# A change to a kernel

A Trainium2 kernel in Tile. Each change is traced through the code before it is run; then its result is given, and at the end why.

## The inputs

From the reference program:

~~~python
D_MODEL = 1024
BATCH = 1
SEQ = 1024
DEPTH = 1
CTX_LEN = 256
GRID_W = 64
D_MIX = 1024
HEAD_DIM = 64
N_Q_HEADS = 8
N_KV_HEADS = 2
Q_PER_KV = N_Q_HEADS // N_KV_HEADS
D_ATTN = N_Q_HEADS * HEAD_DIM
D_KV = N_KV_HEADS * HEAD_DIM
N_GM_GROUPS = 8
GM_GROUP_DIM = 64
D_GM = N_GM_GROUPS * GM_GROUP_DIM
CHUNK = 128
Q_BLOCK = 128
D_IN = D_ATTN + 2 * D_KV + 2 * D_GM
ROPE_THETA = 10000.0
N_EXPERTS = 16
CAPACITY_FACTOR = 2
EXPERT_FF = 2048
EPS = 1e-6
kernel_name = "hybrid_gqa_gmlp_ecmoe_dit_layer"
_drawn_inputs = setup_inputs
def setup_inputs(seed: int = 0) -> dict:
    key = jax.random.key(seed)
    ks = jax.random.split(key, 21)
    f32 = jnp.float32
    L = DEPTH
    def nrm(k, shape, s):
        return jax.random.normal(k, shape, f32) * s
    return {
        "x": nrm(ks[0], (BATCH, SEQ, D_MODEL), 1.0),
        "c": nrm(ks[1], (BATCH, D_MODEL), 1.0),
        "ctx": nrm(ks[2], (BATCH, CTX_LEN, D_MODEL), 1.0),
        "c_ctx": nrm(ks[3], (D_MODEL,), 1.0),
        "w_mod": nrm(ks[4], (L, D_MODEL, 6 * D_MODEL), D_MODEL ** -0.5),
        "b_mod": nrm(ks[5], (L, 6 * D_MODEL), 0.02),
        "g_mix": 1.0 + nrm(ks[6], (L, D_MODEL), 0.02),
        "g_ffn": 1.0 + nrm(ks[7], (L, D_MODEL), 0.02),
        "w_in": nrm(ks[8], (L, D_MODEL, D_IN), D_MODEL ** -0.5),
        "q_gain": 1.0 + nrm(ks[9], (L, HEAD_DIM), 0.02),
        "k_gain": 1.0 + nrm(ks[10], (L, HEAD_DIM), 0.02),
        "v_gain": 1.0 + nrm(ks[11], (L, D_GM), 0.02),
        "w_s": nrm(ks[12], (L, N_GM_GROUPS, CHUNK, CHUNK), CHUNK ** -0.5),
        "b_s": 1.0 + nrm(ks[13], (L, N_GM_GROUPS, CHUNK), 0.02),
        "w_out": nrm(ks[14], (L, D_MIX, D_MODEL), D_MIX ** -0.5),
        "w_router": nrm(ks[15], (L, D_MODEL, N_EXPERTS), D_MODEL ** -0.5),
        "w1": nrm(ks[16], (L, N_EXPERTS, D_MODEL, EXPERT_FF), D_MODEL ** -0.5),
        "w3": nrm(ks[17], (L, N_EXPERTS, D_MODEL, EXPERT_FF), D_MODEL ** -0.5),
        "w2": nrm(ks[18], (L, N_EXPERTS, EXPERT_FF, D_MODEL), EXPERT_FF ** -0.5),
        "g_final": 1.0 + nrm(ks[19], (D_MODEL,), 0.02),
    }
def setup_inputs(seed=0):
    import zlib
    import numpy as np
    out = dict(_drawn_inputs(seed))
    spreads = {}
    factors = {'ctx': 4.481,
     'g_mix': 2.947,
     'g_ffn': 2.778,
     'q_gain': 8.0,
     'k_gain': 8.0,
     'v_gain': 4.111,
     'b_s': 3.405,
     'g_final': 2.832}
    for name, (base, spread) in spreads.items():
        noise = np.random.default_rng([zlib.crc32(name.encode()), seed]).standard_normal(out[name].shape)
        drawn = base * np.exp(spread * noise) if base else spread * noise
        out[name] = __import__('jax').numpy.asarray(drawn.astype(out[name].dtype))
    for name, factor in factors.items():
        out[name] = (out[name] * factor).astype(out[name].dtype)
    return out
~~~

## The kernel

This version passes the check below. Parts that the changes do not touch are left out, as marked.

~~~python
from contextlib import ExitStack
from itertools import chain
import concourse.bass as bass
import concourse.tile as tile
from concourse import mybir
from concourse._compat import with_exitstack
F32 = mybir.dt.float32
F32R = mybir.dt.float32r
BF = mybir.dt.bfloat16
I32 = mybir.dt.int32
AF = mybir.ActivationFunctionType
OP = mybir.AluOpType
AX = mybir.AxisListType
PSUM = bass.MemoryType.PSUM
P = 128
D = 1024
S = 1024
CTX = 256
NT = S // P
NC = CTX // P
NK = NT + NC
DJ = D // P
HD = 64
NQ = 8
NKV = 2
QPK = NQ // NKV
NE = 16
CAP = 128
FF = 2048
EPS = 1e-6
BIG = 4096.0
def rows(ap, r0, nr, c0, nc_):
    w = ap.shape[-1]
    return bass.AP(tensor=ap.tensor, offset=ap.offset + r0 * w + c0,
                   ap=[[w, P], [P * w, nr // P], [1, nc_]])
def bcast(ap, n):
    return bass.AP(tensor=ap.tensor, offset=ap.offset, ap=[[0, P], [1, n]])
@with_exitstack
def layer(ctx: ExitStack, tc: tile.TileContext, a, out, dbg=None):
    nc = tc.nc
    dbg = dbg or {}
    def pool(name, bufs=1, side=None, **kw):
        return tc.alloc_tile_pool(name=name, bufs=bufs, side=side, reuse_waits="tile", **kw)
    acc = tc.dram_tile([S, D], F32, name="acc")
    xn2d = tc.dram_tile([S, D], F32, name="xn2d")
    consts = pool("consts")
    rawp = pool("rawp", 2, side="right")
    whl = pool("whl", 6, side="right")
    def w_pair():
        return [[whl.tile([P, 2, 512], F32R, name=n) for n in ("whi", "wlo")] for _ in range(2)]
    def w_part(pair, jj):
        return [w[:, jj % 2, :] for w in pair[jj // 2]]
    ident = consts.tile([P, P], F32, name="ident")
# ... lines 54 to 56 left out
    sel4 = consts.tile([4, 2], F32, name="sel4")
    nc.vector.tensor_add(sel4, ident[:4, 0:2], ident[:4, 2:4])
    mhalf = consts.tile([P, 20], F32, name="mhalf")
    nc.vector.memset(mhalf, -0.5)
    junk = consts.tile([P, 1], F32, name="junk")
    onec = consts.tile([P, 1], F32, name="onec")
    nc.vector.memset(onec, 1.0)
    def rsqrt_mean(dst, ss, n, w):
        nc.vector.tensor_scalar(dst, ss, 1.0 / n, EPS, op0=OP.mult, op1=OP.add)
        nc.gpsimd.tensor_tensor(dst, dst, mhalf[:, :w], op=OP.pow)
    NV = 32 + 48 + 8
    colv = consts.tile([P, NV], F32, name="colv")
    csil = consts.tile([P, DJ, 2], F32, name="csil")
    c4 = consts.tile([P, DJ, 4], F32R, name="c4")
    modc = consts.tile([P, 16, 2], F32, name="modc")
    modl = consts.tile([P, 32], F32, name="modl")
    B1, B2 = modc[:, 0:8, :], modl[:, 8:16]
    G1 = consts.tile([P, DJ, 2], F32, name="G1")
    G2 = consts.tile([P, DJ], F32, name="G2")
    wr = consts.tile([P, DJ, NE], F32, name="wr")
    brow = consts.tile([P, NE], F32, name="brow")
    affs = consts.tile([P, NT, NE], F32, name="affs")
    gate = consts.tile([P, NE], F32, name="gate")
    idx = consts.tile([P, NE], I32, name="idx")
    mixp = pool("mixp")
    HA = [mixp.tile([P, 2, DJ, P], F32R, name=f"H{i}") for i in range(2)]
    gms = pool("gms")
    def gm_tile(dt):
        return gms.tile([P, 4096], dt, name="gm")
    kvp = pool("kvp")
    K1 = kvp.tile([P, NKV, NK * P], F32R, name="K1")
    V = kvp.tile([P, NK * NKV, HD], F32, name="V")
    cosG, sinG = (kvp.tile([P, NT, 2, 32], F32, name=n) for n in ("cosG", "sinG"))
    QD = [kvp.tile([P, NQ, 2, HD], F32, name="qd")]
    pa = pool("pa", 1)
    HL = [kvp.tile([P, 4, DJ, P], F32R, name="HL0")]
    def h1_tiles(dt):
        return [kvp.tile([P, 4, DJ, P], dt, name=n) for n in ("HL1", "HH1")]
    def h_part(w, t):
        return (HA[t // 2][:, t % 2] if t < 4 else HH1[:, t - 4]) if w == 0 else HL[t // 4][:, t % 4]
# ... lines 97 to 100 left out
    vecs = xs.tile([NV, P], F32, name="vecs")
    nc.scalar.activation(csil[:, 0, 0:1], onec, AF.Silu)
    for r0, n, src in ((0, 8, "c"), (8, 8, "c_ctx")):
        nc.sync.dma_start(vecs[r0:r0 + n], a[src].rearrange("(r p) -> r p", p=P))
    pv = psA.tile([P, 512], F32, name="tp", bufs=3)
# ... lines 106 to 108 left out
    nc.vector.tensor_sub(c4[:, :, 2:4], csil, c4[:, :, 0:2].bitcast(F32))
    def split_to(hi, lo, src, eng=None):
        nc.scalar.copy(hi, src)
        (eng or nc.vector).tensor_tensor(lo, src, hi.bitcast(F32), op=OP.subtract)
    XS = {}
    gm4 = gm_tile(F32)
    def x_load(kt):
        XS[kt] = gm4[:, (kt - 4) * D:(kt - 3) * D] if 4 <= kt < 8 else xs.tile(
            [P, D], F32, name="x", bufs=4)
        nc.sync.dma_start(XS[kt], a["x"][kt * P:(kt + 1) * P, :] if kt < NT else
                          a["ctx"][(kt - NT) * P:(kt - NT + 1) * P, :])
    def x_prep(kt):
        x = XS[kt]
        jk = xs.tile([P, D], BF, name="jk")
        r = xs.tile([P, 1], F32, name="r", bufs=3)
        nc.scalar.activation(jk, x, AF.Square, accum_out=r)
        rsqrt_mean(r, r, D, 1)
        yield
        nc.vector.tensor_scalar(x, x, r, None, op0=OP.mult)
        yield
    def x_steps(kts):
        gs = [x_prep(kt) for kt in kts]
        next(gs[0])
        for g, g2 in zip(gs, gs[1:] + [iter(())]):
            next(g2, None)
            yield
            next(g)
            yield
    def modulate(g, n, j):
        i = 1 if g == 2 else 0
        pt = psA.tile([P, 512], F32, name="tp", bufs=3)[:, :n * P]
        for t in range(n):
            nc.tensor.transpose(pt[:, t * P:(t + 1) * P], XS[g * 4 + t][:, j * P:(j + 1) * P], ident)
        h = xs.tile([P, 512], F32, name="h", bufs=2)[:, :n * P]
        pv, hv = (w.rearrange("p (t c) -> p t c", t=n) for w in (pt, h))
        parts = [(slice(0, 2), HA[0]), (slice(2, 4), HA[1])] if g == 0 else [(slice(0, n), HH1 if g == 1 else HHC)]
        for t, hi in parts:
            nc.scalar.activation(hi[:, :, j, :], pv[:, t], AF.Identity, scale=G1[:, j, i:i + 1], bias=B1[:, j, i:i + 1])
        nc.vector.tensor_scalar(h, pt, G1[:, j, i:i + 1], B1[:, j, i:i + 1], op0=OP.mult, op1=OP.add)
        for t, hi in parts:
            nc.vector.tensor_sub(HL[g][:, t, j, :], hv[:, t], hi[:, :, j, :].bitcast(F32))
    def kv_group(g, side, steps):
        n = 2 if g == 2 else 4
        ps = [psA.tile([P, 512], F32, name="pj", bufs=4) for _ in range(n)]
# ... lines 153 to 169 left out
    pm1 = psA.tile([P, 512], F32, name="pk", bufs=1)[:, :32].rearrange("p (b i) -> p b i", i=2)
    wraw = [rawp.tile([P, 4, 512], F32, name="raw") for _ in range(2)]
# ... lines 172 to 174 left out
    wraw += [rawp.tile([P, 4, 512], F32, name="raw") for _ in range(2)]
    CB = (2, 3, 0, 1)
    def mod_load(n):
        nc.sync.dma_start(wraw[n], rows(a["w_mod"], n % 2 * 512, 512, CB[n // 2] * 512, 512))
    def mod_rows(n):
        jh = n % 2
        if jh == 0:
            XS["pr"] = psA.tile([P, 512], F32, name="pj", bufs=4)
        pr = XS["pr"]
        pair = w_pair()
        for h in range(2):
            split_to(*pair[h], wraw[n][:, h * 2:h * 2 + 2, :])
        for jj in range(4):
# ... lines 188 to 191 left out
    def mod_columns(n, pr):
        mr = xs.tile([P, 512], F32, name="h", bufs=2)[:4]
        nc.vector.tensor_copy(mr, pr[:4, :])
        for b in range(4):
            nc.tensor.matmul(pm1[:, CB[n] * 4 + b, :], mr[:, b * P:(b + 1) * P], sel4, start=True, stop=True)
    for n in range(2):
        mod_load(n)
    for r0, nr, src in ((16, 8, "g_mix"), (24, 8, "g_ffn"), (32, 48, "b_mod"), (80, 8, "b_s")):
# ... lines 200 to 207 left out
    pr = None
    for n in range(8):
        mod_rows(n)
        if n == 2:
            pv = psA.tile([P, 512], F32, name="tp", bufs=3)
# ... lines 213 to 217 left out
        pr = XS["pr"]
# ... lines 219 to 240 left out
    wraw = [rawp.tile([P, 4, 512], F32, name="raw") for _ in range(2)]
    wb = [w_pair() for _ in range(2)]
    for jh in range(2):
        nc.sync.dma_start(wraw[jh], rows(a["w_in"], jh * 512, 512, c0, 512))
    def w_steps():
        for jh in range(2):
            for jj in range(4):
                split_to(*w_part(wb[jh], jj), wraw[jh][:, jj, :], nc.gpsimd)
                yield
    wkv = [[w.rearrange("p a b -> p (a b)").rearrange("p (j c) -> p j c", j=4) for w in h] for h in wkv]
    cosT, sinT = (pa.tile([P, NT, 32], F32, name=n) for n in ("cosT", "sinT"))
    qgb = pa.tile([P, 2, 32], F32, name="qgb")
    kgb = pa.tile([P, HD], F32, name="kgb")
    vgb = pa.tile([P, 512], F32, name="vgb")
    wsT = pa.tile([P, 8, P], F32, name="wsT")
    kraw = pa.tile([P, NK, NKV, HD], F32, name="kraw")
# ... lines 257 to 264 left out
    HHC = gmc[:, 0]
# ... lines 266 to 273 left out
    wsr = pq_.tile([P, 8, P], F32, name="kr")
    nc.sync.dma_start(wsr, a["w_s"].rearrange("g i j -> i g j"))
    NS = 3 * NT
    C0 = (768 + 512, 768, 0)
    plan = {}
    def at(s, k, f, *args):
        plan.setdefault((s, k), []).append((f, args))
    wst = [wb, [None, None], [None, None]]
    wrest = rawp.tile([P, 4, 512], F32, name="raw")
    def w_load(n, jh, jj):
        r0 = jh * 512 + jj * P
        nc.sync.dma_start(wrest[:, jj, :], a["w_in"][r0:r0 + P, C0[n]:C0[n] + 512])
    def w_split(n, jh, jj):
        if jj == 0:
            wst[n][jh] = w_pair()
        split_to(*w_part(wst[n][jh], jj), wrest[:, jj, :], nc.vector if jh and jj % 2 == 0 else nc.gpsimd)
    for n in (1, 2):
        s0 = (n - 1) * NT
        for jj in range(4):
# ... lines 293 to 296 left out
    wg = rawp.tile([P, 4, 512], F32, name="raw")
    gs = {}
    def g_load(n):
        if n < 64:
            cb, j = divmod(n, DJ)
            nc.sync.dma_start(wg[:, n % 4, :], a["w_mod"][j * P:(j + 1) * P, 2048 + cb * 512:2560 + cb * 512])
    def g_unit(n):
        cb, j = divmod(n, DJ)
        if n < 64:
            if j == 0:
                gs[cb] = pq_.tile([P, 512], F32, name="g", bufs=2)
# ... lines 308 to 312 left out
        if j == 2 and cb:
            gs["pm"] = psA.tile([P, 512], F32, name="pk", bufs=1)
# ... lines 315 to 330 left out
    def k_norm(step):
        kv = kraw.rearrange("p t g d -> p (t g) d")
        if step == 0:
            ks["big"] = pq_.tile([P, NK, NKV, HD], F32, name="big")
            ks["ss"] = pq_.tile([P, NK * NKV], F32, name="kss")
# ... lines 336 to 344 left out
        if step == 4:
            ks["kr"] = pq_.tile([P, NT, NKV * 2, 32], F32, name="kr")
# ... lines 347 to 359 left out
    def k_pair(t2, step):
        if step == 0:
            kd = ks["kd"] = pq_.tile([P, 2, NKV, 2, HD], F32, name="vp")
# ... lines 363 to 366 left out
        if step == 1:
            pk = psA.tile([P, 512], F32, name="tp", bufs=3)
# ... lines 369 to 383 left out
    def ws_transposed():
        for h in range(2):
            pw = psA.tile([P, 512], F32, name="tp", bufs=3)
            for g in range(4):
                nc.tensor.transpose(pw[:, g * P:(g + 1) * P], wsr[:, h * 4 + g, :], ident)
            nc.scalar.copy(wsT[:, h * 4:h * 4 + 4, :], pw.rearrange("p (g i) -> p g i", g=4))
    at(0, 7, ws_transposed)
    ps = {}
    vst = {}
    def v_norm(t):
        vg = vst[t] = pq_.tile([P, 512], F32, name="vv", bufs=2)
        nc.scalar.activation(vg, ps[t], AF.Gelu)
        sq = pq_.tile([P, 512], BF, name="jk")
        r = vst["r", t] = pq_.tile([P, 1], F32, name="r", bufs=2)
        nc.scalar.activation(sq, vg, AF.Square, accum_out=r)
        rsqrt_mean(r, r, 512, 1)
    def v_gain(t):
        if t % 2 == 0:
            vst["vp"] = pq_.tile([P, 8, 2, 64], F32, name="vp")
        nc.vector.scalar_tensor_tensor(vst["vp"][:, :, t % 2, :], vst[t].rearrange("p (g d) -> p g d", g=8),
                                       vst["r", t], vgb.rearrange("p (g d) -> p g d", g=8), op0=OP.mult, op1=OP.mult)
    def v_mix(t, hf):
        pm = vst["pm", hf] = psA.tile([P, 512], F32, name="tp", bufs=3).rearrange("p (g s d) -> p g s d", g=4, s=2)
        for gg in range(4):
            nc.tensor.matmul(pm[:, gg], wsT[:, hf * 4 + gg, :], vst["vp"][:, hf * 4 + gg], start=True, stop=True)
    def v_bias(t, hf):
        for s_ in range(2):
            nc.vector.tensor_tensor(
                gmall[t + s_].rearrange("p (g d) -> p g d", g=8)[:, hf * 4:hf * 4 + 4, :], vst["pm", hf][:, :, s_, :],
                bsc[:, hf * 4:hf * 4 + 4].unsqueeze(2).to_broadcast([P, 4, 64]), op=OP.add)
# ... lines 414 to 422 left out
    def u_gate(s):
        u = pq_.tile([P, 512], F32, name="vv", bufs=2)
        nc.scalar.activation(u, ps[s], AF.Gelu)
        nc.gpsimd.tensor_tensor(gmall[s - NT], gmall[s - NT], u, op=OP.mult)
# ... lines 427 to 429 left out
    def q_tables():
        g = qgb[:, None].to_broadcast([P, NT, 2, 32])
        nc.gpsimd.tensor_tensor(cosG, cosT.unsqueeze(2).to_broadcast([P, NT, 2, 32]), g, op=OP.mult)
        nc.gpsimd.tensor_tensor(sinG, sinT.unsqueeze(2).to_broadcast([P, NT, 2, 32]), g, op=OP.mult)
    at(14, 7, q_tables)
    qst = {}
    def q_norm(t):
        if t == 0:
            qst["tmp"] = pq_.tile([P, NK, NKV, HD], F32, name="big").rearrange("p t g d -> p (t g d)")
        sq = qst["tmp"][:, :512]
        nc.scalar.activation(sq, ps[2 * NT + t], AF.Square)
        ss = qst["ss", t] = kvp.tile([P, NQ], F32, name="ss", bufs=2)
        nc.vector.tensor_reduce(out=ss, in_=sq.rearrange("p (h d) -> p h d", h=NQ), axis=AX.X, op=OP.add)
        rsqrt_mean(ss, ss, HD, NQ)
    def q_gain(t):
        if t < NT - 1:
            qn = pq_.tile([P, NQ, HD], F32, name="vv", bufs=2)
        else:
            qn = pb_.tile([P, 512], F32, name="pf", bufs=4).rearrange("p (h d) -> p h d", h=NQ)
# ... lines 449 to 457 left out
    def q_rotate(t):
        qn = qst[t]
        xv = qn.rearrange("p h (s i) -> p h s i", s=2)
        if t % 4 == 0:
            w = mixp.tile([P, 2048], F32, name=f"H{t // 4}")
            qall.extend(w[:, i * 512:(i + 1) * 512] for i in range(4))
        dv = qall[t].rearrange("p (h s i) -> p h s i", h=NQ, s=2)
        ts = qst["tmp"][:, 512:1024] if t < NT - 1 else pb_.tile([P, 512], F32, name="pf", bufs=4)
# ... lines 466 to 478 left out
    def small_loads():
        nc.sync.dma_start(qgb.rearrange("p s i -> p (s i)"), bcast(a["q_gain"], HD))
        nc.sync.dma_start(wr, a["w_router"].rearrange("(j p) e -> p j e", p=P))
# ... lines 482 to 484 left out
    QAB = [[hflat[0][:, 2560:3072], hflat[0][:, 3072:3584]], [hflat[0][:, 3584:], hflat[1][:, 3584:]]]
    VH, VL = (hflat[i][:, :(1 + 2 * NK * NKV) * HD] for i in (1, 2))
    def k_second(g):
        nc.scalar.copy(K2[:HD, g], K1[:HD, g])
    def k_ones():
        nc.gpsimd.memset(K2[HD:].bitcast(F32), 1.0 / HD)
    def exp_table():
        nc.scalar.activation(junk, onec, AF.Exp)
    def v_ones():
        for w, val in ((VH, 1.0), (VL, 0.0)):
            w = w.rearrange("p (b d) -> p b d", d=HD)
            nc.gpsimd.memset(w[:, ::2, :].bitcast(F32), val)
    def v_split():
        hi, lo = (w.rearrange("p (b d) -> p b d", d=HD)[:, 1::2, :] for w in (VH, VL))
        split_to(hi, lo, V)
# ... lines 500 to 505 left out
    HORD = (0, 2, 1, 3)
    U = {}
    def head(u, psum, tags):
        ptile = lambda k: psum.tile([P, 512], F32, name=tags[k][0], bufs=tags[k][1])
# ... lines 510 to 520 left out
        QA, QB = QAB[0][u % 2], QAB[1][u % 2]
# ... lines 522 to 524 left out
        mx = kvp.tile([P, QPK, 3], F32, name="mx", bufs=2)
# ... lines 526 to 542 left out
        m4 = kvp.tile([P, QPK], F32, name="m4", bufs=2)
# ... lines 544 to 552 left out
    def head0(n):
        for _ in range(n):
            next(h0, None)
# ... lines 556 to 558 left out
    for s in range(NS):
        n, t = divmod(s, NT)
        p = ps[s] = psA.tile([P, 512], F32, name="pj", bufs=4)
# ... lines 562 to 570 left out
        for f, args in plan[sk]:
# ... lines 572 to 579 left out
    psA.release()
    def dump(name, tl):
        if name in dbg:
            nc.gpsimd.dma_start(dbg[name], tl)
    psB = pool("psB", 1, space=PSUM)
    gtp = pool("gtp", side="right")
    gt1b = pb_.tile([P, D], F32, name="gt1b")
    gt2b = gtp.tile([P, D], F32, name="gt2b")
    def gates():
        nc.vector.scalar_tensor_tensor(G2, modl[:, 16:24], 1.0, gffnc, op0=OP.add, op1=OP.mult)
        pr = psB.tile([P, 512], F32, name="tp", bufs=2)
# ... lines 591 to 594 left out
        nc.vector.tensor_tensor(wr, wr, G2.unsqueeze(2).to_broadcast([P, DJ, NE]), op=OP.mult)
        yield
        for c0, dst in ((0, gt1b), (24, gt2b)):
            for hf in range(2):
                pb = psB.tile([P, 512], F32, name="tp", bufs=2)
# ... lines 600 to 604 left out
    def scores(u, kt):
        QA, QB = U[u]
        g = u % NKV
        pst = psB.tile([P, 512], F32, name="st", bufs=2)
        nc.tensor.matmul(pst, K1[:, g, kt * P:(kt + 1) * P], QA, start=True, stop=False)
        nc.tensor.matmul(pst, K2[:, g, kt * P:(kt + 1) * P], QB, start=False, stop=True)
        pf = pb_.tile([P, 512], F32, name="pf", bufs=4)
        nc.scalar.activation(pf, pst, AF.Exp, scale=HD ** -0.5)
        ph = pb_.tile([P, 512], F32R, name="ph", bufs=LAG + 1)
# ... lines 614 to 617 left out
        pl = pb_.tile([P, 512], F32R, name="pl", bufs=LAG + 1)
        (nc.vector if kt in PL_DVE else nc.gpsimd).tensor_tensor(pl, pf, ph.bitcast(F32), op=OP.subtract)
        return ph, pl
    def values(u, k, ph, pl):
        t, g = divmod(u, NKV)
        if k == 0:
            U["po", u] = psB.tile([P, 512], F32, name="po", bufs=2)
# ... lines 625 to 631 left out
        if k == NK - 1:
            del U["po", u], U[u]
            rec = pb_.tile([P, 256], F32, name="rec", bufs=1)
# ... lines 635 to 641 left out
    def w_out(cb, jh, later=None):
        raw = rawp.tile([P, 4, 512], F32, name="raw")
# ... lines 644 to 646 left out
        for jj in range(4):
# ... lines 648 to 656 left out
    NU = NT * NKV
    LAG = 4
    PL_DVE = (2, 6)
# ... lines 660 to 687 left out
    rt = pool("rt", side="right")
    psC = pool("psC", 1, space=PSUM)
    pc_ = pool("pc", 1)
    w4 = [raw4.tile([P, 4, 512], F32R, name="raw") for _ in range(2)]
    wob[1][1] = [[w[:, h * 2:h * 2 + 2, :] for w in w4] for h in range(2)]
    for jj in range(4):
        split_to(*w_part(wob[1][1], jj), wlast[0][:, jj, :])
    upper = pc_.tile([P, P], BF, name="upper")
# ... lines 696 to 698 left out
    ones_bf = pc_.tile([P, P], BF, name="ones_bf")
    nc.vector.memset(ones_bf, 1.0)
    slots = rt.tile([P, CAP], F32, name="slots")
    nc.gpsimd.iota(slots, pattern=[[1, CAP]], base=-int(BIG), channel_multiplier=0,
                   allow_small_or_imprecise_dtypes=True)
    info = rt.tile([P, NT, NE, 5], BF, name="info")
    pos = rt.tile([P, NT, NE], F32, name="pos")
    for t in range(NT):
        nc.vector.memset(info[:, t, :, 0:1], float(t))
    pio = pc_.tile([P, 1], F32, name="pio")
    nc.gpsimd.iota(pio, pattern=[[0, 1]], base=0, channel_multiplier=1, allow_small_or_imprecise_dtypes=True)
    nc.vector.tensor_copy(info[:, :, :, 1], pio[:, :, None].to_broadcast([P, NT, NE]))
    def cleaners(x, n):
        d = n // 2
        while d:
            y = pc_.tile([NE, CAP], F32, name="bit", bufs=4)
            xv, yv = (v.rearrange("e (b s d) -> e b s d", s=2, d=d) for v in (x, y))
            nc.vector.tensor_tensor(yv[:, :, 0, :], xv[:, :, 0, :], xv[:, :, 1, :], op=OP.max)
            nc.vector.tensor_tensor(yv[:, :, 1, :], xv[:, :, 0, :], xv[:, :, 1, :], op=OP.min)
            x = y
            d //= 2
            yield
        return x
    TOP = {}
    def sort_chunk(t, src):
        h = CAP // 2
        l = pc_.tile([NE, CAP], F32, name="l", bufs=2)
# ... lines 726 to 734 left out
        x = pc_.tile([NE, CAP], F32, name="bit", bufs=4)
# ... lines 736 to 739 left out
        if 0 < t < NT - 1:
            y = pc_.tile([NE, CAP], F32, name="bit", bufs=4)
# ... lines 742 to 744 left out
        if t < NT - 1:
            y = pc_.tile([NE, CAP], F32, name="top", bufs=2)
# ... lines 747 to 750 left out
    def c_load(t):
        xr = pc_.tile([P, D], F32, name="xr", bufs=3)
        nc.sync.dma_start(xr, a["x"][t * P:(t + 1) * P, :])
        mh = pc_.tile([P, DJ, P], F32R, name="mh", bufs=2)
        ml = pc_.tile([P, DJ, P], F32R, name="ml", bufs=2)
        split_to(mh[:, :4, :], ml[:, :4, :], qall[t].rearrange("p (j t) -> p j t", j=4), nc.gpsimd)
        pt = psC.tile([P, 512], F32, name="tp", bufs=2)
        for jj in range(4):
            nc.tensor.transpose(pt[:, jj * P:(jj + 1) * P], gmall[t][:, jj * P:(jj + 1) * P], ident)
        split_to(mh[:, 4:, :], ml[:, 4:, :], pt.rearrange("p (j t) -> p j t", j=4))
        return xr, mh, ml
    def c_proj(ps, mh, ml, cb, js):
        for j in js:
            hi, lo = w_part(wob[cb][j // 4], j % 4)
            nc.tensor.matmul(ps, mh[:, j, :], hi, start=(j == 0), stop=False)
            nc.tensor.matmul(ps, mh[:, j, :], lo, start=False, stop=False)
            nc.tensor.matmul(ps, ml[:, j, :], hi, start=False, stop=(j == DJ - 1))
    def c_half(t, cb, ps, xr, sq):
        sl = slice(cb * 512, (cb + 1) * 512)
        nc.vector.tensor_add(xr[:, sl], ps, xr[:, sl])
        jk = pc_.tile([P, 512], BF, name="jk", bufs=1)
# ... lines 772 to 776 left out
        TOP["pow"] = nc.gpsimd.tensor_tensor(sq[:, 2:3], sq[:, 1:2], mhalf[:, :1], op=OP.pow)
        nc.scalar.dma_start(acc[t * P:(t + 1) * P, :], xr)
        xn = pc_.tile([P, D], F32, name="xn", bufs=2)
        (nc.vector if t == NT - 1 else nc.gpsimd).tensor_scalar(xn, xr, sq[:, 2:3], None, op0=OP.mult)
        nc.scalar.dma_start(xn2d[t * P:(t + 1) * P, :], xn)
    def c_logits(hf, xr, pl):
        pt = psC.tile([P, 512], F32, name="tp", bufs=2)
        for jj in range(4):
            nc.tensor.transpose(pt[:, jj * P:(jj + 1) * P], xr[:, (hf * 4 + jj) * P:(hf * 4 + jj + 1) * P], ident)
        xT = pc_.tile([P, 4, P], F32, name="xT", bufs=2)
        (nc.vector if hf else nc.scalar).__getattribute__("tensor_copy" if hf else "copy")(
            xT, pt.rearrange("p (j t) -> p j t", j=4))
        for jj in range(4):
            j = hf * 4 + jj
            nc.tensor.matmul(pl[:, :NE], xT[:, jj, :], wr[:, j, :], start=(j == 0), stop=(j == DJ - 1))
    def c_soft(t, pl, r, dst):
        lg = pc_.tile([P, NE], F32, name="lg", bufs=2)
        st = pc_.tile([P, 4], F32, name="stt", bufs=2)
        nc.vector.scalar_tensor_tensor(lg, pl[:, :NE], r, brow, op0=OP.mult, op1=OP.add)
        nc.vector.tensor_reduce(out=st[:, 0:1], in_=lg, axis=AX.X, op=OP.max, negate=True)
        nc.scalar.activation(lg, lg, AF.Exp, bias=st[:, 0:1], accum_out=st[:, 1:2])
        nc.vector.reciprocal(st[:, 2:3], st[:, 1:2])
        nc.vector.tensor_scalar(affs[:, t, :], lg, st[:, 2:3], None, op0=OP.mult)
        pT = psC.tile([P, 512], F32, name="pr", bufs=3)
        nc.tensor.transpose(pT[:NE, :P], affs[:, t, :], ident)
        nc.vector.tensor_copy(dst, pT[:NE, :P])
    ld, run = {0: c_load(0)}, iter(())
    back = None
    for t in range(NT + 1):
        if t < NT:
            xr, mh, ml = ld.pop(t)
            ps = psC.tile([P, 512], F32, name="pj", bufs=3)
            c_proj(ps, mh, ml, 0, range(DJ))
        if back is not None:
            tb, xb, pb, sqb = back
            c_logits(1, xb, pb)
            dst = pc_.tile([NE, CAP], F32, name="adst", bufs=2)
            c_soft(tb, pb, sqb[:, 2:3], dst)
            run = chain(run, sort_chunk(tb, dst))
        if t < NT:
            sq = pc_.tile([P, 4], F32, name="sq", bufs=3)
            c_half(t, 0, ps, xr, sq)
            ps = psC.tile([P, 512], F32, name="pj", bufs=3)
            c_proj(ps, mh, ml, 1, range(4))
            pl = psC.tile([P, 512], F32, name="pr", bufs=3)
# ... lines 822 to 832 left out
    def parts(dst3, src):
        t1 = pc_.tile([P, NT, NE], F32, name="pos2")
        nc.vector.tensor_copy(dst3[:, :, :, 2], src)
        nc.vector.tensor_sub(t1, src, dst3[:, :, :, 2])
        nc.vector.tensor_copy(dst3[:, :, :, 3], t1)
        nc.vector.tensor_sub(t1, t1, dst3[:, :, :, 3])
        nc.vector.tensor_copy(dst3[:, :, :, 4], t1)
    parts(info, affs)
    mm = pc_.tile([NE, CAP + 1], F32, name="mm")
# ... lines 842 to 844 left out
    vstar = pc_.tile([NE, 1], F32, name="vstar")
    nc.vector.tensor_reduce(out=vstar, in_=mm, axis=AX.X, op=OP.max)
    pth = psC.tile([P, 512], F32, name="pr", bufs=3)
    nc.tensor.transpose(pth[:, 0:NE], vstar.to_broadcast([NE, P]), ident[:NE, :NE])
    ge = pc_.tile([P, NT, 2, NE], BF, name="ge")
# ... lines 850 to 852 left out
    pp_ = psC.tile([P, 512], F32, name="pr", bufs=3)
    pn = psC.tile([P, 512], F32, name="pr", bufs=3)
    ppv = pp_[:, :NT * 2 * NE].rearrange("p (t a e) -> p t (a e)", t=NT, a=2)
    gev = ge.rearrange("p t a e -> p t (a e)")
    nc.tensor.matmul(ppv, upper, gev, start=True, stop=False, skip_group_check=True)
    for c in range(NT - 1):
        nc.tensor.matmul(ppv[:, c + 1:, :], ones_bf, gev[:, c:c + 1, :].to_broadcast([P, NT - 1 - c, 2 * NE]),
                         start=False, stop=(c == NT - 2), skip_group_check=True)
    for c in range(NT):
        nc.tensor.matmul(pn[:, :NE], ones_bf, gev[:, c, :NE], start=(c == 0), stop=(c == NT - 1))
    above = pc_.tile([P, 1, NE], F32, name="above")
    nc.vector.tensor_copy(above[:, 0, :], pn[:, :NE])
    pos2 = pc_.tile([P, NT, NE], F32, name="pos2")
    nc.vector.scalar_tensor_tensor(pos, ppv[:, :, :NE], -BIG, ge[:, :, 0, :], op0=OP.add, op1=OP.mult)
    nc.vector.tensor_tensor(pos2, ppv[:, :, NE:], above.to_broadcast([P, NT, NE]), op=OP.add)
    nc.vector.scalar_tensor_tensor(pos2, pos2, -BIG, ge[:, :, 1, :], op0=OP.add, op1=OP.mult)
    nc.vector.tensor_add(pos, pos, pos2)
    dump("aff", affs)
    psC.release()
    pc_.release()
    gms.release()
    mixp.release()
    psD = pool("psD", 1, space=PSUM)
    raw3 = pool("raw3", 7)
    pd = pool("pd", 1)
    after_pow = TOP["pow"].ins
    turn = {"r": 0, "n": 0}
    RAWS = (rawp,) * 2 + (raw2,) * 3 + (raw3,) * 4 + (raw4,) * 2 + (raw3,) * 3
    def raw_tile():
        turn["r"] += 1
        return RAWS[(turn["r"] - 1) % len(RAWS)].tile([P, 4, 512], F32, name="raw")
    def block(src):
        raw = raw_tile()
        v = raw if src.shape[1] == 4 else raw.rearrange("p a b -> p (a b)").rearrange("p (j c) -> p j c", j=2)
        nc.sync.dma_start(v, src)
        pair = w_pair()
        if turn["n"] < 3:
            for j in range(4):
                with tc.issue_after(after_pow):
                    split_to(*w_part(pair, j), raw[:, j, :], nc.gpsimd)
        else:
            for h in range(2):
                split_to(*pair[h], raw[:, h * 2:h * 2 + 2, :])
        turn["n"] += 1
        return pair
    sel = rt.tile([P, NE, 5], F32, name="sel")
    def choose(e0, e1):
        px = psD.tile([P, 512], F32, name="tp", bufs=2)
        pxv = px[:, :NE * 5].rearrange("p (e k) -> p e k", e=NE)
        for e in range(e0, e1):
            oh = rt.tile([P, NT, CAP], BF, name="oh", bufs=1)
            nc.vector.tensor_tensor(oh, slots[:, None, :].to_broadcast([P, NT, CAP]),
                                    pos[:, :, e:e + 1].to_broadcast([P, NT, CAP]), op=OP.is_equal)
            for c in range(NT):
                nc.tensor.matmul(pxv[:, e, :], oh[:, c, :], info[:, c, e, :], start=(c == 0), stop=(c == NT - 1),
                                 skip_group_check=True)
        es = slice(e0, e1)
        nc.vector.tensor_copy(sel[:, es, :], pxv[:, es, :])
        nc.vector.scalar_tensor_tensor(idx[:, es], sel[:, es, 0], float(P), sel[:, es, 1], op0=OP.mult, op1=OP.add)
        nc.vector.tensor_add(gate[:, es], sel[:, es, 2], sel[:, es, 3])
        nc.vector.tensor_add(gate[:, es], gate[:, es], sel[:, es, 4])
    def gather(e):
        xe = pd.tile([P, D], F32, name="xe", bufs=1)
        nc.gpsimd.indirect_dma_start(out=xe, out_offset=None, in_=xn2d,
                                     in_offset=bass.IndirectOffsetOnAxis(ap=idx[:, e:e + 1], axis=0))
        xh = pd.tile([P, DJ, P], F32R, name="xh", bufs=2)
        xl = pd.tile([P, DJ, P], F32R, name="xl", bufs=2)
        for hf in range(2):
            hs = slice(hf * 4, hf * 4 + 4)
            pt = psD.tile([P, 512], F32, name="tp", bufs=2)
            for jj in range(4):
                nc.tensor.transpose(pt[:, jj * P:(jj + 1) * P], xe[:, (hf * 4 + jj) * P:(hf * 4 + jj + 1) * P], ident)
            xf = pd.tile([P, 4, P], F32, name="xf", bufs=2)
            for jj in range(4):
                j, p = hf * 4 + jj, pt[:, jj * P:(jj + 1) * P]
                if hf:
                    nc.vector.tensor_scalar(xf[:, jj, :], p, G2[:, j:j + 1], B2[:, j:j + 1], op0=OP.mult, op1=OP.add)
                else:
                    nc.scalar.activation(xf[:, jj, :], p, AF.Identity, scale=G2[:, j:j + 1], bias=B2[:, j:j + 1])
            split_to(xh[:, hs, :], xl[:, hs, :], xf)
        return xh, xl
    def up(e, q):
        xh, xl = XE[e]
        ps = [psD.tile([P, 512], F32, name=f"p{i}", bufs=2) for i in (1, 3)]
        for jh in range(2):
            for p, w in zip(ps, ("w1", "w3")):
                pair = block(rows(a[w][e], jh * 512, 512, q * 512, 512))
                for jj in range(4):
                    j = jh * 4 + jj
                    hi, lo = w_part(pair, jj)
                    nc.tensor.matmul(p, xh[:, j, :], hi, start=(j == 0), stop=False)
                    nc.tensor.matmul(p, xh[:, j, :], lo, start=False, stop=False)
                    nc.tensor.matmul(p, xl[:, j, :], hi, start=False, stop=(j == DJ - 1))
        return ps
    def down(e, q, p1, p3):
        s = pd.tile([P, 512], F32, name="s", bufs=1)
        nc.scalar.activation(s, p1, AF.Silu)
        nc.vector.tensor_mul(s, s, p3)
        pt = psD.tile([P, 512], F32, name="tp", bufs=2)
        for i in range(4):
            nc.tensor.transpose(pt[:, i * P:(i + 1) * P], s[:, i * P:(i + 1) * P], ident)
        th = pd.tile([P, 4, P], F32R, name="th", bufs=1)
        tl = pd.tile([P, 4, P], F32R, name="tl", bufs=1)
        split_to(th, tl, pt.rearrange("p (j t) -> p j t", j=4))
        if q == 0:
            PY[e] = [psD.tile([P, 512], F32, name=f"py{i}", bufs=1) for i in range(2)]
        py = PY[e]
        for fh in range(2):
            pair = block(rows(a["w2"][e], q * 512 + fh * 256, 256, 0, D))
            for ff in range(2):
                f = fh * 2 + ff
                hi, lo = (w.rearrange("p a b -> p (a b)") for w in pair[ff])
                fst, lst = q == 0 and f == 0, q == 3 and f == 3
                for cb in range(2):
                    sl = slice(cb * 512, (cb + 1) * 512)
                    nc.tensor.matmul(py[cb], th[:, f, :], hi[:, sl], start=fst, stop=False)
                    nc.tensor.matmul(py[cb], th[:, f, :], lo[:, sl], start=False, stop=False)
                    nc.tensor.matmul(py[cb], tl[:, f, :], hi[:, sl], start=False, stop=lst)
        if q < 3:
            return
        ye = pd.tile([P, D], F32, name="xe", bufs=1)
        for cb in range(2):
            sl = slice(cb * 512, (cb + 1) * 512)
            nc.vector.scalar_tensor_tensor(ye[:, sl], py[cb], gate[:, e:e + 1], gt2b[:, sl], op0=OP.mult, op1=OP.mult)
        nc.gpsimd.indirect_dma_start(out=acc, out_offset=bass.IndirectOffsetOnAxis(ap=idx[:, e:e + 1], axis=0),
                                     in_=ye, in_offset=None, compute_op=OP.add)
        del XE[e], PY[e]
    choose(0, 1)
    XE, PY = {0: gather(0)}, {}
    prev = None
    for i in range(NE * 4):
        e, q = divmod(i, 4)
        ps = up(e, q)
        if e == 0 and q < 3:
            choose(1 + 5 * q, 6 + 5 * q)
        if prev is not None:
            down(*prev)
        prev = (e, q, *ps)
        if q == 2 and e + 1 < NE:
            XE[e + 1] = gather(e + 1)
    down(*prev)
    pd.release()
    pe = pool("pe", 1)
    gfb = pe.tile([P, D], F32, name="gfb")
    nc.gpsimd.dma_start(gfb, bcast(a["g_final"], D))
    for t in range(NT):
        y = pe.tile([P, D], F32, name="y", bufs=4)
        nc.sync.dma_start(y, acc[t * P:(t + 1) * P, :])
        j = pe.tile([P, D], F32, name="j", bufs=2)
        r = pe.tile([P, 1], F32, name="r", bufs=2)
# ... lines 1003 to 1005 left out
        nc.scalar.dma_start(out[t * P:(t + 1) * P, :], y)
    for p in (pe, raw3, psD, rt, raw4, raw2, gtp, whl, rawp, consts):
        p.release()
_INS = {"x": (S, D), "c": (D,), "ctx": (CTX, D), "c_ctx": (D,), "w_mod": (D, 6 * D), "b_mod": (6 * D,),
        "g_mix": (D,), "g_ffn": (D,), "w_in": (D, 1792), "q_gain": (HD,), "k_gain": (HD,), "v_gain": (512,),
        "w_s": (8, P, P), "b_s": (8 * P,), "w_out": (D, D), "w_router": (D, NE), "w1": (NE, D, FF),
        "w3": (NE, D, FF), "w2": (NE, FF, D), "g_final": (D,)}
def _tables(np):
    inv = np.float32(10000.0) ** (-np.arange(16, dtype=np.float32) / np.float32(16))
    n = np.arange(S)
    ang = np.concatenate([(n // 64).astype(np.float32)[:, None] * inv,
                          (n % 64).astype(np.float32)[:, None] * inv], axis=1).astype(np.float32)
    lay = lambda t: np.ascontiguousarray(t.astype(np.float32).reshape(NT, P, 32).transpose(1, 0, 2))
    return {"cos_t": lay(np.cos(ang)), "sin_t": lay(np.sin(ang))}
def kernel(**inputs):
# ... lines 1021 to 1027 left out
    for name, v in host.items():
        arrays[f"in_{name}_dram"] = v
        aps[name] = nc.dram_tensor(f"in_{name}_dram", v.shape, mybir.dt.from_np(v.dtype), kind="ExternalInput").ap()
    out = nc.dram_tensor("out_0_dram", (S, D), F32, kind="ExternalOutput").ap()
# ... lines 1032 to 1036 left out
~~~

## The check

Each version is built for the chip and then run in the instruction-level simulator with its race detector on. The run must end, and the outputs must be finite and agree with the reference within bounds. A version can fail by a data race, a semaphore race, a deadlock, NaN or inf, wrong values, a read of memory that it has not written, or a refusal by the build. The simulator fills memory that was never written with NaN and refuses most reads of bytes that still belong to an earlier tile. Tile gives a tile its slot at its first write; tiles of one tag take their slots in the order in which the code first writes them, while other ready work may be reordered; a deadlock over slots is found when the kernel is built.

## Change 1, to the kernel above

~~~diff
--- before.py
+++ after.py
@@ -875,122 +875,170 @@
     psD = pool("psD", 1, space=PSUM)
     raw3 = pool("raw3", 7)
     pd = pool("pd", 1)
-    after_pow = TOP["pow"].ins
-    turn = {"r": 0, "n": 0}
+    mD = tc.manual_schedule()
+    mD.__enter__()
     RAWS = (rawp,) * 2 + (raw2,) * 3 + (raw3,) * 4 + (raw4,) * 2 + (raw3,) * 3
-    def raw_tile():
-        turn["r"] += 1
-        return RAWS[(turn["r"] - 1) % len(RAWS)].tile([P, 4, 512], F32, name="raw")
-    def block(src):
-        raw = raw_tile()
-        v = raw if src.shape[1] == 4 else raw.rearrange("p a b -> p (a b)").rearrange("p (j c) -> p j c", j=2)
-        nc.sync.dma_start(v, src)
-        pair = w_pair()
-        if turn["n"] < 3:
-            for j in range(4):
-                with tc.issue_after(after_pow):
-                    split_to(*w_part(pair, j), raw[:, j, :], nc.gpsimd)
+    NQT = NE * 4
+    sel = rt.tile([P, NE, 5], F32, name="sel")
+    BLK, HALF = [], []
+    for i in range(NQT + 1):
+        if i < NQT:
+            e, q = divmod(i, 4)
+            for w in ("w1", "w3"):
+                for jh in range(2):
+                    HALF += [(len(BLK), hf, i, w, jh * 2 + hf) for hf in range(2)]
+                    BLK.append(rows(a[w][e], jh * 512, 512, q * 512, 512))
+        if i:
+            e, q = divmod(i - 1, 4)
+            for fh in range(2):
+                HALF += [(len(BLK), hf, i, "w2", fh * 2 + hf) for hf in range(2)]
+                BLK.append(rows(a["w2"][e], q * 512 + fh * 256, 256, 0, D))
+    raws, pairs = {}, {}
+    def load(n):
+        if n < len(BLK):
+            raws[n] = RAWS[n % len(RAWS)].tile([P, 4, 512], F32, name="raw")
+            src = BLK[n]
+            nc.sync.dma_start(raws[n] if src.shape[1] == 4 else raws[n].rearrange("p a b -> p (a b)").rearrange(
+                "p (j c) -> p j c", j=2), src)
+    def split(m, eng=None):
+        if m < len(HALF):
+            n, hf = HALF[m][:2]
+            pairs[m] = [whl.tile([P, 2, 512], F32R, name=nm) for nm in ("whi", "wlo")]
+            if eng is None:
+                split_to(*pairs[m], raws[n][:, hf * 2:hf * 2 + 2, :])
+            else:
+                for j in range(2):
+                    split_to(*(w[:, j, :] for w in pairs[m]), raws[n][:, hf * 2 + j, :], eng)
+            if hf:
+                del raws[n]
+                load(n + len(RAWS))
+    for n in range(len(RAWS)):
+        load(n)
+    for m in range(6):
+        split(m, nc.gpsimd)
+    def choose(e):
+        px = psD.tile([P, 512], F32, name="tp", bufs=2)
+        oh = rt.tile([P, NT, CAP], BF, name="oh", bufs=1)
+        nc.vector.tensor_tensor(oh, slots[:, None, :].to_broadcast([P, NT, CAP]),
+                                pos[:, :, e:e + 1].to_broadcast([P, NT, CAP]), op=OP.is_equal)
+        for c in range(NT):
+            nc.tensor.matmul(px[:, :5], oh[:, c, :], info[:, c, e, :], start=(c == 0), stop=(c == NT - 1))
+        nc.vector.tensor_copy(sel[:, e, :], px[:, :5])
+        nc.vector.scalar_tensor_tensor(idx[:, e:e + 1], sel[:, e, 0:1], float(P), sel[:, e, 1:2], op0=OP.mult, op1=OP.add)
+        nc.vector.tensor_add(gate[:, e:e + 1], sel[:, e, 2:3], sel[:, e, 3:4])
+        nc.vector.tensor_add(gate[:, e:e + 1], gate[:, e:e + 1], sel[:, e, 4:5])
+    XE, G = {}, {}
+    def gather(e):
+        G["xe"] = pd.tile([P, D], F32, name="xe", bufs=1)
+        nc.gpsimd.indirect_dma_start(out=G["xe"], out_offset=None, in_=xn2d,
+                                     in_offset=bass.IndirectOffsetOnAxis(ap=idx[:, e:e + 1], axis=0))
+    def x_turn(e, hf):
+        if hf == 0:
+            XE[e] = [pd.tile([P, DJ, P], F32R, name=n, bufs=2) for n in ("xh", "xl")]
+        G["pt", hf] = psD.tile([P, 512], F32, name="tp", bufs=2)
+        for jj in range(4):
+            nc.tensor.transpose(G["pt", hf][:, jj * P:(jj + 1) * P],
+                                G["xe"][:, (hf * 4 + jj) * P:(hf * 4 + jj + 1) * P], ident)
+    def x_scale(hf):
+        xf = G["xf", hf] = pd.tile([P, 4, P], F32, name="xf", bufs=2)
+        for jj in range(4):
+            j, p = hf * 4 + jj, G["pt", hf][:, jj * P:(jj + 1) * P]
+            if hf:
+                nc.vector.tensor_scalar(xf[:, jj, :], p, G2[:, j:j + 1], B2[:, j:j + 1], op0=OP.mult, op1=OP.add)
+            else:
+                nc.scalar.activation(xf[:, jj, :], p, AF.Identity, scale=G2[:, j:j + 1], bias=B2[:, j:j + 1])
+    def x_split(e, hf):
+        hs = slice(hf * 4, hf * 4 + 4)
+        split_to(XE[e][0][:, hs, :], XE[e][1][:, hs, :], G["xf", hf])
+    def silu(i):
+        s = G["s"] = pd.tile([P, 512], F32, name="s", bufs=1)
+        nc.scalar.activation(s, PS[i][0], AF.Silu)
+    def hidden(i):
+        nc.vector.tensor_mul(G["s"], G["s"], PS[i][1])
+    def h_turn(i):
+        G["ph"] = psD.tile([P, 512], F32, name="tp", bufs=2)
+        for k in range(4):
+            nc.tensor.transpose(G["ph"][:, k * P:(k + 1) * P], G["s"][:, k * P:(k + 1) * P], ident)
+    def h_high():
+        G["th"], G["tl"] = (pd.tile([P, 4, P], F32R, name=n, bufs=1) for n in ("th", "tl"))
+        nc.scalar.copy(G["th"], G["ph"].rearrange("p (j t) -> p j t", j=4))
+    def h_low():
+        nc.vector.tensor_sub(G["tl"], G["ph"].rearrange("p (j t) -> p j t", j=4), G["th"].bitcast(F32))
+    def y_scale(e, cb):
+        if cb == 0:
+            G["ye"] = pd.tile([P, D], F32, name="xe", bufs=1)
+        sl = slice(cb * 512, (cb + 1) * 512)
+        nc.vector.scalar_tensor_tensor(G["ye"][:, sl], PY[e][cb], gate[:, e:e + 1], gt2b[:, sl], op0=OP.mult, op1=OP.mult)
+    def y_add(e):
+        nc.gpsimd.indirect_dma_start(out=acc, out_offset=bass.IndirectOffsetOnAxis(ap=idx[:, e:e + 1], axis=0),
+                                     in_=G["ye"], in_offset=None, compute_op=OP.add)
+    plan = {}
+    PS, PY = {}, {}
+    for i in range(NQT):
+        at(i, 5, silu, i)
+        at(i, 9, hidden, i)
+        at(i, 11, h_turn, i)
+        at(i + 1, 0, h_high)
+        at(i + 1, 2, h_low)
+    for e in range(NE):
+        if e < NE - 1:
+            at(4 * e + 5, 0, y_scale, e, 0)
+            at(4 * e + 5, 1, y_scale, e, 1)
+            at(4 * e + 5, 1, y_add, e)
+        if e:
+            at(e - 1, 3, choose, e)
+            at(4 * e - 3, 6, gather, e)
+            for hf in range(2):
+                at(4 * e - 2, 4 + hf, x_turn, e, hf)
+                at(4 * e - 2, 6 + hf, x_scale, hf)
+                at(4 * e - 2, 8 + hf, x_split, e, hf)
+    choose(0)
+    gather(0)
+    for hf in range(2):
+        x_turn(0, hf)
+        x_scale(hf)
+        x_split(0, hf)
+    LA = 4
+    k, now = 0, 0
+    for h, (n, hf, i, w, part) in enumerate(HALF):
+        if i != now:
+            for k in range(k, 12):
+                for f, args in plan.pop((now, k), ()):
+                    f(*args)
+            k, now = 0, i
+        if h + LA >= 6:
+            split(h + LA)
+        pr = pairs.pop(h)
+        if w == "w2":
+            e, q = divmod(i - 1, 4)
+            if q == 0 and part == 0:
+                PY[e] = [psD.tile([P, 512], F32, name=f"py{c}", bufs=1) for c in range(2)]
+            hi, lo = (x.rearrange("p a b -> p (a b)") for x in pr)
+            th, tl = G["th"][:, part, :], G["tl"][:, part, :]
+            fst, lst = q == 0 and part == 0, q == 3 and part == 3
+            for cb in range(2):
+                sl = slice(cb * 512, (cb + 1) * 512)
+                nc.tensor.matmul(PY[e][cb], th, hi[:, sl], start=fst, stop=False)
+                nc.tensor.matmul(PY[e][cb], th, lo[:, sl], start=False, stop=False)
+                nc.tensor.matmul(PY[e][cb], tl, hi[:, sl], start=False, stop=lst)
         else:
-            for h in range(2):
-                split_to(*pair[h], raw[:, h * 2:h * 2 + 2, :])
-        turn["n"] += 1
-        return pair
-    sel = rt.tile([P, NE, 5], F32, name="sel")
-    def choose(e0, e1):
-        px = psD.tile([P, 512], F32, name="tp", bufs=2)
-        pxv = px[:, :NE * 5].rearrange("p (e k) -> p e k", e=NE)
-        for e in range(e0, e1):
-            oh = rt.tile([P, NT, CAP], BF, name="oh", bufs=1)
-            nc.vector.tensor_tensor(oh, slots[:, None, :].to_broadcast([P, NT, CAP]),
-                                    pos[:, :, e:e + 1].to_broadcast([P, NT, CAP]), op=OP.is_equal)
-            for c in range(NT):
-                nc.tensor.matmul(pxv[:, e, :], oh[:, c, :], info[:, c, e, :], start=(c == 0), stop=(c == NT - 1),
-                                 skip_group_check=True)
-        es = slice(e0, e1)
-        nc.vector.tensor_copy(sel[:, es, :], pxv[:, es, :])
-        nc.vector.scalar_tensor_tensor(idx[:, es], sel[:, es, 0], float(P), sel[:, es, 1], op0=OP.mult, op1=OP.add)
-        nc.vector.tensor_add(gate[:, es], sel[:, es, 2], sel[:, es, 3])
-        nc.vector.tensor_add(gate[:, es], gate[:, es], sel[:, es, 4])
-    def gather(e):
-        xe = pd.tile([P, D], F32, name="xe", bufs=1)
-        nc.gpsimd.indirect_dma_start(out=xe, out_offset=None, in_=xn2d,
-                                     in_offset=bass.IndirectOffsetOnAxis(ap=idx[:, e:e + 1], axis=0))
-        xh = pd.tile([P, DJ, P], F32R, name="xh", bufs=2)
-        xl = pd.tile([P, DJ, P], F32R, name="xl", bufs=2)
-        for hf in range(2):
-            hs = slice(hf * 4, hf * 4 + 4)
-            pt = psD.tile([P, 512], F32, name="tp", bufs=2)
-            for jj in range(4):
-                nc.tensor.transpose(pt[:, jj * P:(jj + 1) * P], xe[:, (hf * 4 + jj) * P:(hf * 4 + jj + 1) * P], ident)
-            xf = pd.tile([P, 4, P], F32, name="xf", bufs=2)
-            for jj in range(4):
-                j, p = hf * 4 + jj, pt[:, jj * P:(jj + 1) * P]
-                if hf:
-                    nc.vector.tensor_scalar(xf[:, jj, :], p, G2[:, j:j + 1], B2[:, j:j + 1], op0=OP.mult, op1=OP.add)
-                else:
-                    nc.scalar.activation(xf[:, jj, :], p, AF.Identity, scale=G2[:, j:j + 1], bias=B2[:, j:j + 1])
-            split_to(xh[:, hs, :], xl[:, hs, :], xf)
-        return xh, xl
-    def up(e, q):
-        xh, xl = XE[e]
-        ps = [psD.tile([P, 512], F32, name=f"p{i}", bufs=2) for i in (1, 3)]
-        for jh in range(2):
-            for p, w in zip(ps, ("w1", "w3")):
-                pair = block(rows(a[w][e], jh * 512, 512, q * 512, 512))
-                for jj in range(4):
-                    j = jh * 4 + jj
-                    hi, lo = w_part(pair, jj)
-                    nc.tensor.matmul(p, xh[:, j, :], hi, start=(j == 0), stop=False)
-                    nc.tensor.matmul(p, xh[:, j, :], lo, start=False, stop=False)
-                    nc.tensor.matmul(p, xl[:, j, :], hi, start=False, stop=(j == DJ - 1))
-        return ps
-    def down(e, q, p1, p3):
-        s = pd.tile([P, 512], F32, name="s", bufs=1)
-        nc.scalar.activation(s, p1, AF.Silu)
-        nc.vector.tensor_mul(s, s, p3)
-        pt = psD.tile([P, 512], F32, name="tp", bufs=2)
-        for i in range(4):
-            nc.tensor.transpose(pt[:, i * P:(i + 1) * P], s[:, i * P:(i + 1) * P], ident)
-        th = pd.tile([P, 4, P], F32R, name="th", bufs=1)
-        tl = pd.tile([P, 4, P], F32R, name="tl", bufs=1)
-        split_to(th, tl, pt.rearrange("p (j t) -> p j t", j=4))
-        if q == 0:
-            PY[e] = [psD.tile([P, 512], F32, name=f"py{i}", bufs=1) for i in range(2)]
-        py = PY[e]
-        for fh in range(2):
-            pair = block(rows(a["w2"][e], q * 512 + fh * 256, 256, 0, D))
-            for ff in range(2):
-                f = fh * 2 + ff
-                hi, lo = (w.rearrange("p a b -> p (a b)") for w in pair[ff])
-                fst, lst = q == 0 and f == 0, q == 3 and f == 3
-                for cb in range(2):
-                    sl = slice(cb * 512, (cb + 1) * 512)
-                    nc.tensor.matmul(py[cb], th[:, f, :], hi[:, sl], start=fst, stop=False)
-                    nc.tensor.matmul(py[cb], th[:, f, :], lo[:, sl], start=False, stop=False)
-                    nc.tensor.matmul(py[cb], tl[:, f, :], hi[:, sl], start=False, stop=lst)
-        if q < 3:
-            return
-        ye = pd.tile([P, D], F32, name="xe", bufs=1)
-        for cb in range(2):
-            sl = slice(cb * 512, (cb + 1) * 512)
-            nc.vector.scalar_tensor_tensor(ye[:, sl], py[cb], gate[:, e:e + 1], gt2b[:, sl], op0=OP.mult, op1=OP.mult)
-        nc.gpsimd.indirect_dma_start(out=acc, out_offset=bass.IndirectOffsetOnAxis(ap=idx[:, e:e + 1], axis=0),
-                                     in_=ye, in_offset=None, compute_op=OP.add)
-        del XE[e], PY[e]
-    choose(0, 1)
-    XE, PY = {0: gather(0)}, {}
-    prev = None
-    for i in range(NE * 4):
-        e, q = divmod(i, 4)
-        ps = up(e, q)
-        if e == 0 and q < 3:
-            choose(1 + 5 * q, 6 + 5 * q)
-        if prev is not None:
-            down(*prev)
-        prev = (e, q, *ps)
-        if q == 2 and e + 1 < NE:
-            XE[e + 1] = gather(e + 1)
-    down(*prev)
+            if w == "w1" and part == 0:
+                PS[i] = [psD.tile([P, 512], F32, name=f"p{c}", bufs=2) for c in (1, 3)]
+            p = PS[i][w == "w3"]
+            xh, xl = XE[i // 4]
+            for jj in range(2):
+                j = part * 2 + jj
+                hi, lo = (x[:, jj, :] for x in pr)
+                nc.tensor.matmul(p, xh[:, j, :], hi, start=(j == 0), stop=False)
+                nc.tensor.matmul(p, xh[:, j, :], lo, start=False, stop=False)
+                nc.tensor.matmul(p, xl[:, j, :], hi, start=False, stop=(j == DJ - 1))
+        for f, args in plan.pop((i, k), ()):
+            f(*args)
+        k += 1
+    for cb in range(2):
+        y_scale(NE - 1, cb)
+    y_add(NE - 1)
+    mD.__exit__(None, None, None)
     pd.release()
     pe = pool("pe", 1)
     gfb = pe.tile([P, D], F32, name="gfb")
~~~

### Trace

1. Hunk inventory (one hunk, phase D).
- `after_pow`, `turn`, `raw_tile` and `block` go. `mD = tc.manual_schedule()` is entered after the pools `psD`, `raw3`, `pd` and left before `pd.release()`.
- `BLK`/`HALF` list the weight blocks and their halves. `load` touches tag `raw` of four pools; `split` touches `whi`/`wlo` of `whl`.
- `choose` now handles one expert: `tp`, `oh`, `sel`, `idx`, `gate`.
- `gather`, `x_turn`, `x_scale`, `x_split` touch `xe`, `tp`, `xf`, `xh`, `xl`.
- `silu`, `hidden`, `h_turn`, `h_high`, `h_low` touch `s`, `tp`, `th`, `tl`.
- `y_scale` and `y_add` touch `xe`, `py0`, `py1`, `acc`.
- `plan` is rebound and filled by `at`; a new loop over `HALF` issues the matmuls and runs plan entries.

2. Names. `at` closes over `plan` of `layer`, so `plan = {}` rebinds what it uses. `k` and `now` are set to 0 before the loop. `for k in range(k, 12)` evaluates its range first; starting at 12 it is empty. These close.

3. Weight indexing. For i = 0, `HALF` holds 8 halves: w1 parts 0..3, then w3 parts 0..3. For i = 1..63 it holds 12, with w2 parts 0..3 at k = 8..11. For i = 64 the `if i < NQT` arm is skipped, so only four w2 halves exist, at k = 0..3. In `up`, `j = part * 2 + jj` runs 0..7, with start at j = 0 and stop at j = 7. A w2 half flattens `[P, 2, 512]` to one 1024-wide row block, matching f = part. Indices close.

4. Weight slots. Does the lookahead outrun six `whi`/`wlo` slots? Splits 0..5 run first; at h = 2, split 6 takes the slot of half 0, whose matmuls were issued at h = 0. In general split h+4 reuses half h-2. At the end `m < len(HALF)` stops it. `RAWS` has 14 entries and load n+14 is issued after the second split of block n. The tile counts per pool over one turn are rawp 2, raw2 3, raw3 7, raw4 2; raw2 and raw4 are created in omitted lines, and the list itself is unchanged. Closed as far as printed.

5. PSUM. Bytes per partition: `tp` 2, `p1` 2, `p3` 2, `py0` 1, `py1` 1, eight banks of 2 KiB. The Trainium skill's PSUM page gives exactly eight. `px[:, :5]` is now one group per bank, opened and closed by its own eight matmuls. Closed.

6. `tp` turn-over at a crowded place, i = 2. `ph(1)` is written at (1,11) and read at (2,0) and (2,2). `choose(3)` takes the other slot at (2,3) and its vector copy follows. `x_turn(1, 0)` at (2,4) takes `ph`'s slot after `h_low`; `x_turn(1, 1)` at (2,5) takes `px`'s slot. Every earlier reader has already been issued. Closed.

7. `xe` with one slot. `gather(1)` at (1,6), read at (2,4) and (2,5). `ye` of expert 0 at (5,0), (5,1), added at (5,1). `gather(2)` at (5,6). `choose(e)` runs at (e-1,3), before `gather(e)` at (4e-3,6): for e = 1, (0,3) against (1,6); for e = 15, (14,3) against (57,6). Ordered.

8. `py`. Expert e's first w2 half is at i = 4e+1, k = 8; `y_scale` of e-1 is at (4e+1, 0) and (4e+1, 1). Its last w2 half is at (4e, 11). For e = 1: last matmul (4,11), reads (5,0)/(5,1), new tile (5,8). Closed for the single slot.

9. Hidden chain, first trips. i = 0: `silu` (0,5), after w1 finished at k = 3. `hidden` (0,9) and `h_turn` (0,11) do not meet a half, since i = 0 has only k = 0..7, but the flush `for k in range(k, 12)` runs from 8 and pops both before i = 1. Then `h_high` at (1,0), `h_low` at (1,2), and the w2 halves at (1,8)..(1,11) read `G["th"]`, `G["tl"]`. Producer precedes consumer by six halves.

10. Middle trip, i = 30: `h_turn(29)` at (29,11), `h_high` (30,0), `h_low` (30,2), w2 at (30,8). `h_high` replaces `th` after (29,11), the last reader of the old tile. Same order; fine.

11. Last trip, i = 64. `at(i + 1, 0, h_high)` and `at(i + 1, 2, h_low)` with i = 63 land at (64,0) and (64,2). But step 3 puts the w2 halves of quarter 63 at k = 0..3 there, not 8..11. Does any line run plan entries before the matmuls of a half? The body does `split`, `pairs.pop(h)`, matmuls, and only then `for f, args in plan.pop((i, k), ())`. The flush at the change from 63 to 64 pops only (63, k), with k already 12. So:
- (64,0): matmuls use `G["th"]`, `G["tl"]` still holding hidden quarter 62, against the w2 rows of quarter 63, part 0. Then `h_high` creates new `th` and `tl` Python tiles and writes only `th`.
- (64,1): `tl = G["tl"][:, 1, :]` is the new tile. Its only writer, `h_low`, has not been issued. `nc.tensor.matmul(PY[e][cb], tl, hi[:, sl], ...)` reads it.
- (64,2): again reads the new `tl`, part 2; `h_low` follows after the matmul.
- (64,3): the first half with both parts written.

12. Could dependency tracking repair this? Dependencies follow the code's order: a read issued before a write becomes a write-after-read, not a wait for data. The new `tl` has one writer, after the reads. Since a tile gets its slot at its first write, the reads at (64,1) and (64,2) concern a tile with no slot or contents of its own; the single `tl` slot last belonged to the earlier tile. The read cannot be served from its own written bytes on any schedule.

13. Remaining places. `y_scale(15, cb)` after the loop reads `py` after (64,3), and its arithmetic is ordered. The first tile use under `mD`, `choose(0)`, `gather(0)`, `x_turn(0, hf)`, comes before the loop and has writers first. In program order every other consumer follows its producer, so in-order queues find no cycle over data in the printed lines. GpSimd operands (`split_to` on SBUF) touch no PSUM.

14. Weighing. Two faults at i = 64: stale `th`/`tl` at (64,0), giving wrong finite sums for expert 15, and a read of `tl` before any write at (64,1) and (64,2). Both are certain. The stale product would show only when the outputs are compared, whereas the unwritten tile is met when that read is built or executed, so it comes first. A small part of the doubt is whether the builder reports it as a refusal or as a deadlock over the slot. The forecast is a failure by a read of a tile that was never written.

Verdict before the run: it reads memory that it has not written, or goes out of bounds (chance of passing: 3 in 100).

### Result

The version read memory that it had not written, or went out of bounds.

~~~text
RuntimeError: Attempt to read data for sbuf tensor tl_17280 (id: 3239) accessed memory that's potentially conflicting with
  - tl_17152 (line 963, id: 3214)
~~~

## Trying a fix

Step 11 already found this fault. The message's `tl_17280` is the `tl` that `h_high` creates at (64,0), read at (64,1) before `h_low`; `tl_17152`, created on line 963, is hidden quarter 62's tile. The repair must run both functions after (63,11)'s matmuls and before (64,0)'s.

~~~diff
--- before.py
+++ after.py
@@ -979,6 +979,6 @@
         at(i, 9, hidden, i)
         at(i, 11, h_turn, i)
-        at(i + 1, 0, h_high)
-        at(i + 1, 2, h_low)
+        at(*((i + 1, 0) if i < NQT - 1 else (i, 11)), h_high)
+        at(*((i + 1, 2) if i < NQT - 1 else (i, 11)), h_low)
     for e in range(NE):
         if e < NE - 1:
~~~

At i = 63, half 11 exists, and its plan entries follow its matmuls. They now run as `h_turn`, `h_high`, `h_low`, so the old `th` and `tl` have had their last reads, and all four halves at i = 64 find both parts written. Slot counts and space do not change. The remaining risk is a deadlock or race that the early stop hid, mainly in lines left out around the manual schedule. Chance of passing: 82 in 100.

The patched version passed the check.

The run bears out the repaired order, and the check met no further fault behind the first; the patched version was not run on a chip. The patch cures the fault: quarter 63's split is issued before its w2 halves. It gives up, for that quarter alone, the planned spacing of `h_turn`, `h_high` and `h_low` across halves; the other quarters keep it. No other printed plan entry needs the same change.

## Why change 1 failed

The check's description decides it: most reads of bytes that still belong to an earlier tile are refused, this matmul's read of them through the new `tl` among them, and with `bufs=1` there is no other slot. Before the change, `down` called `split_to(th, tl, ...)` ahead of its w2 matmuls in every quarter, the last included.

A chip's result would be wrong (not run): the code's order multiplies quarter 63's weights by quarter 62's hidden values in part 0, and by its low parts in parts 1 and 2, giving wrong sums for expert 15.

The trace in hindsight. Step 11 decided it, by counting four w2 halves at `i = 64` and setting them against entries at (64,0) and (64,2). The result settles step 14's doubt between a build refusal, a slot deadlock and a read error: it was a read error.

Step 13 is false in "The first tile use under `mD`, `choose(0)`": six `split` calls and seventeen `load` calls, three of them inside `split`, come first. Each `raw`, `whi` and `wlo` tile is written before its reader, so the verdict is unaffected. Step 3's "In `up`" names a function that the change removes; the line it quotes stands in the `else` arm of the new loop, and its indices are right. Step 5's "Bytes per partition" is a wrong unit: the counts are tiles of one 2 KiB bank each, and their sum of eight banks is right.

The second fault, stale `th`/`tl` at (64,0), is absent from the patched version: both are rewritten at (63,11). Step 4's slot counts for `raw2` and `raw4` rest on left-out lines, as it says.

To carry over. When a loop is rewritten as a plan keyed by position, run the drain trip by hand: where it has fewer units, consumers move to earlier positions, and producers keyed for a full trip may be issued after them.
